# A change to a kernel

A Trainium2 kernel in raw Bass. Each change is traced through the code before it is run; then its result is given, and at the end why.

## The inputs

From the reference program:

~~~python
D_MODEL = 2048
BATCH = 1
SEQ = 256
DEPTH = 1
ALPHA = (2.0 * DEPTH) ** 0.25
BETA = (8.0 * DEPTH) ** -0.25
LN_EPS = 1e-5
RMS_EPS = 1e-5
SSD_D_INNER = 2 * D_MODEL
SSD_HEAD_DIM = 64
SSD_N_HEADS = SSD_D_INNER // SSD_HEAD_DIM
SSD_N_GROUPS = 8
SSD_HEADS_PER_GROUP = SSD_N_HEADS // SSD_N_GROUPS
SSD_D_STATE = 128
SSD_CONV_W = 4
SSD_CONV_DIM = SSD_D_INNER + 2 * SSD_N_GROUPS * SSD_D_STATE
SSD_CHUNK = 128
GLA_N_HEADS = 4
GLA_D_KEY = D_MODEL // 2
GLA_D_VALUE = D_MODEL
GLA_HEAD_K = GLA_D_KEY // GLA_N_HEADS
GLA_HEAD_V = GLA_D_VALUE // GLA_N_HEADS
GLA_GATE_RANK = 16
GLA_GATE_NORMALIZER = 16.0
GLA_CHUNK = 64
D_FF = 4 * D_MODEL
IN_SPLIT_SIZES = (SSD_D_INNER, SSD_CONV_DIM, SSD_N_HEADS, GLA_D_KEY, GLA_D_KEY, GLA_D_VALUE, GLA_D_VALUE, GLA_GATE_RANK, D_MODEL, D_MODEL)
D_IN_PROJ = SSD_D_INNER + SSD_CONV_DIM + SSD_N_HEADS + 2 * GLA_D_KEY + 2 * GLA_D_VALUE + GLA_GATE_RANK + 2 * D_MODEL
_first_inputs = first_inputs
DEPTH_2 = 2
GRID_W = 64
def setup_inputs(seed=0):
    out = dict(first_inputs(seed))
    for name, value in second_inputs(seed + 1).items():
        if name != "x":
            out[name + "_2"] = value
    return out
def setup_inputs(seed=0):
    import zlib
    import numpy as np
    out = dict(_drawn_inputs(seed))
    spreads = {}
    factors = {'norm_pre_2': 4.485,
     'norm_post_2': 6.879,
     'a_q_norm_2': 8.0,
     'a_k_norm_2': 8.0,
     'b_q_norm_2': 8.0,
     'b_kv_norm_2': 8.0,
     'c_rpb_2': 8.0}
    for name, (base, spread) in spreads.items():
        noise = np.random.default_rng([zlib.crc32(name.encode()), seed]).standard_normal(out[name].shape)
        drawn = base * np.exp(spread * noise) if base else spread * noise
        out[name] = __import__('jax').numpy.asarray(drawn.astype(out[name].dtype))
    for name, factor in factors.items():
        out[name] = (out[name] * factor).astype(out[name].dtype)
    return out
~~~

## The kernel

This version passes the check below. Parts that the changes do not touch are left out, as marked.

~~~python
from contextlib import ExitStack
import numpy as np
import concourse.bass as bass
import concourse.mybir as mybir
F32 = mybir.dt.float32
F32R = mybir.dt.float32r
ALU = mybir.AluOpType
ACT = mybir.ActivationFunctionType
AX = mybir.AxisListType.X
P = 128
S = 256
NT = S // P
D = 2048
KT = D // P
QK = 2
BLK = 512
NB = D // BLK
RAW_RING = 4
SPLIT_RING = 8
# ... lines 20 to 25 left out
SSD_IN = 2 * D
SSD_G, SSD_HG, SSD_P, SSD_N = 8, 8, 64, 128
SSD_H = SSD_G * SSD_HG
# ... lines 29 to 34 left out
GLA_H, GLA_K, GLA_V, GLA_C, GLA_R = 4, 256, 512, 64, 16
# ... lines 36 to 38 left out
COL_XBC = SSD_IN
COL_BC = COL_XBC + SSD_IN
COL_DT = COL_XBC + SSD_IN + 2 * SSD_G * SSD_N
COL_Q = COL_DT + SSD_H
COL_K = COL_Q + GLA_H * GLA_K
COL_V = COL_K + GLA_H * GLA_K
COL_G = COL_V + D
# ... lines 46 to 51 stand in the diff
B_QL, B_KVL, B_ROPE = 512, 256, 64
GRID = 64
ROWS = S // GRID
WIN_R, WIN_C = 8, 16
# ... lines 56 to 71 left out
DR = 2 * ROWS - 1
# ... lines 73 to 115 left out
        self.number, self.first, self.weight, self.x0, self.kts, self.n = number, first, weight, x0, kts, n
        self.kind, self.info, self.every = kind, info, every
        self.half = number % 2
        self.pieces = max(1, kts // QK)
        self.per = min(QK, kts)
        self.last = first + self.pieces - 1
        self.order, self.tiles = list(range(self.pieces)), None
        self.before, self.ends, self.flush = [], False, False
        self.halved, self.own, self.turns = {}, None, {}
    def tile(self, q, k):
        n = self.order[q] * QK + k
        return self.tiles[n] if self.tiles else self.x0 + n
# ... lines 128 to 151 left out
class Beside:
    def __init__(self, stages, sides):
        self.stages, self.coming, self.running = stages, list(sides), []
    def reach(self, p, every):
        while self.coming and self.coming[0][0] <= p:
            at, name, info = self.coming.pop(0)
            self.running.append([at, at, self.stages[name](*info)])
        for one in list(self.running):
            while one[1] <= p:
                after = next(one[2], "over")
                if after == "over":
                    self.running.remove(one)
                    break
                one[1] = p + every if after is None else one[0] + after
# ... lines 166 to 172 left out
def flat(ap):
    return ap.rearrange("p a b -> p (a b)")
# ... lines 175 to 185 left out
def tokens(t):
    return slice(t * P, (t + 1) * P)
# ... lines 188 to 191 left out
def weight_at(w, col, n):
    w = w.rearrange("(k p) n -> p k n", p=P)
    kts = min(QK, w.shape[1])
    return lambda q: [w[:, q * kts:(q + 1) * kts, col:col + n]]
def schedule(i):
    blocks, sides = [], []
    def block(weight, x0, kts, n, kind, *info, every=2):
        first = blocks[-1].last + 1 if blocks else 0
        blocks.append(Block(len(blocks), first, weight, x0, kts, n, kind, info, every))
        return blocks[-1]
    def beside(b, name, *info, at=None):
        sides.append((b.first + (b.every - 1 if at is None else at), name, info))
    def edge_of(n, last):
        left = HALVED
        for b in reversed(last):
            b.own = n
            for q in range(b.pieces - 1, -1, -1):
# ... lines 209 to 212 left out
        if n < 3:
            last[-1].turns[last[-1].pieces - 1, 1] = (n, 0)
    def edge_into(n, b):
        for q in range(2 * HALVED):
            b.halved[q] = ("begin", n, q // HALVED)
# ... lines 218 to 228 stand in the diff
    for g in range(SSD_G):
        into(COL_XBC + g * BLK)
        into(COL_Z + g * BLK)
# ... lines 232 to 238 stand in the diff
    at = SSD_FIRST + SSD_G * SSD_PACE
    sides.append((at, "gla_begin", ()))
    for h in range(GLA_H):
        sides.append((at + 6 + h * GLA_PACE, "gla", (h,)))
    beside(blocks[-1], "lower", at=0)
    upper = [KT + k if k < KT else k - KT for k in range(2 * KT)]
    for h in range(NB):
        b = block(weight_at(i["w_ssd_branch"][0], h * BLK, BLK), 0, 2 * KT, BLK, "ssd_branch", h, every=1)
        b.tiles = upper
    b.order = b.order[KT // QK:] + b.order[:KT // QK]
    beside(b, "heads_o", at=0)
    b.ends = True
    for j in range(NB):
        b = block(weight_at(i["w_gla_branch"][0], j * BLK, BLK), 0, KT, BLK, "gla_branch", j)
        if j == 0:
            beside(b, "sum_begins", 0)
# ... lines 255 to 275 left out
    for l in range(LAYERS):
# ... lines 277 to 298 left out
        for col in (C2_BG, C2_Q, C2_K, C2_V, C2_G):
# ... lines 300 to 304 left out
        first = A_H + B_H
# ... lines 306 to 318 left out
def emit(nc, ctx, values, i, out):
# ... lines 320 to 331 left out
    def scratch(name, shape):
        return nc.dram_tensor(name, shape, F32, kind="Internal").ap()
    raw = sb("raw", [P, RAW_RING, QK, BLK])
    w_hi = sb("w_hi", [P, SPLIT_RING, QK, BLK], F32R)
    w_lo = sb("w_lo", [P, SPLIT_RING, QK, BLK], F32R)
    x_hi = sb("x_hi", [P, 2 * KT, S], F32R)
    x_lo = sb("x_lo", [P, 2 * KT, S], F32R)
    drained = sb("stage", [P, 2, NT, BLK])
    arena = sb("arena", [P, 14080])
    ident = sb("ident", [P, P])
    columns = sb("columns", [P, LAYERS, KT])
    bank = [ctx.enter_context(nc.psum_tensor(f"bank{b}", [P, BLK], F32)) for b in range(8)]
    class Room:
        def __init__(self, at=0):
# ... lines 346 to 353 left out
            if len(shape) == 3:
                a = a.rearrange("p (a b c) -> p a b c", a=shape[0], b=shape[1])
            return a
# ... lines 357 to 363 stand in the diff
    proj, proj2 = rows(dram["proj"]), rows(dram["proj2"])
    gated = rows(scratch("gated", [S, D]))
    heads_y = turned_scratch("heads_y", SSD_G - SSD_UPPER)
    heads_o = turned_scratch("heads_o", GLA_H)
    hidden_by_feature = [turned_scratch(f"hidden{f}", NB - 1) for f in range(FF // D)]
    by_feature = {("proj", COL_BC + j * BLK): None for j in range(2 * SSD_G * SSD_N // BLK)}
    by_feature.update({("proj", COL_Q + j * BLK): None for j in range(2 * GLA_H * GLA_K // BLK)})
    by_feature.update({("proj2", col): None for col in (C2_Q, C2_K)})
    by_feature = {at: turned_scratch(f"{at[0]}_{at[1]}", 1)[0] for at in by_feature}
    skew = scratch("skew", [C_H * DR, GRID, P])
    decays = scratch("decays", [NT * SSD_H, P])
    blocks, sides = schedule(i)
    places = [(b, q) for b in blocks for q in range(b.pieces)]
    landed = [tally(f"raw{n}_landed", 16) for n in range(RAW_RING)]
    split_hi = tally("split_hi")
    split_lo = tally("split_lo")
    summed = tally("summed")
    drain_act = tally("drain_act")
    drain_dve = tally("drain_dve")
    stored = [tally(f"stored{n}", 16) for n in range(2)]
    branch_out = [tally(f"branch{n}_out", 16) for n in range(2)]
    load = [tally(f"load{n}", 16) for n in range(4)]
# ... lines 386 to 390 left out
    columns_in = tally("columns_in", 16)
# ... lines 392 to 394 left out
    ident_in = tally("ident_in", 16)
# ... lines 396 to 401 left out
    side_out = tally("side_out", 16)
# ... lines 403 to 405 left out
    shared = stage("shared", "pe act dve pool")
# ... lines 407 to 411 left out
    edge = stage("edge")
# ... lines 413 to 418 left out
    def sent_off(c):
        return (branch_out if c.kind == "ssd_branch" else stored)[c.half][c.number]
    def last_store(b, half):
        done = [c for c in blocks[:b.number + 1] if c.half == half and c.kind in ("dram", "shared_in", "ssd_branch")]
        return done[-1] if done else None
# ... lines 424 to 435 stand in the diff
    TAB = 10
    DT, AA, CS, EC, DW, DD = 0, 2, 4, 6, 8, 9
    tab = room(TAB, SSD_H)
    tri, ones = room(P), room(P)
    t_a, t_b, t_c = room(NT, SSD_H), room(NT, SSD_H), room(NT, SSD_H)
    alog, dt_bias = room(SSD_H), room(SSD_H)
# ... lines 442 to 459 left out
    lowt = room(S)
# ... lines 461 to 465 left out
    gk = room(NT, GLA_K)
# ... lines 467 to 490 left out
    junk = drained[:, :, :, :].rearrange("p a t n -> p (a t n)")
# ... lines 492 to 540 left out
    def tensor():
        pe = nc.tensor
        def turn(b, source, n=4):
            for k in range(n):
                op = pe.transpose(bank[b][:, k * P:(k + 1) * P], source[:, k * P:(k + 1) * P], ident[:, :])
            return op
        def zeros(n):
            for _ in range(n):
                pe.matmul(bank[7][:, 0:P], drained[:, 1, 0, 0:P], drained[:, 1, 0, 0:P], start=True, stop=True)
        def at_start():
            pe.wait_ge(*start.dve["zeros"])
# ... lines 552 to 580 stand in the diff
            n2 = NT * SSD_H
            pe.matmul(bank[4][:, 0:n2], tri, flat(tab[:, AA:AA + 2, :]), start=True, stop=True)
            pe.wait_ge(*shared.pool["ones"])
# ... lines 584 to 587 left out
            pe.transpose(bank[6][:, 0:P], flat(tab[:, CS:CS + 2, :]), ident[:, :]).then_inc(*shared.pe("cst"))
# ... lines 589 to 617 left out
        def gla_head(h):
            yield GLA_STEP["gk"]
            if h == 0:
                pe.wait_ge(*load[2]["low"])
# ... lines 622 to 628 left out
            op.then_inc(*gla.pe("gk", h))
            yield GLA_STEP["cs"]
            pe.wait_ge(*gla.dve["gk", h])
# ... lines 632 to 662 left out
        def nothing(*_):
            yield
# ... lines 665 to 670 left out
        def latents(l):
            for n, at in ((1, 4), (0, 10)):
                x, _, w, tiles = la.parts[n]
# ... lines 674 to 685 left out
        def attend(key, at, q_of, k_of, value, probs, pt, gate, rotated=None):
# ... lines 687 to 732 left out
        def grouped(l, u):
# ... lines 734 to 754 left out
        def neighbour(l):
            key = (l, "c", 0)
            yield from attend(key, UNIT_STEP["scores"], lambda h: nu.qt[:, h, :], lambda h: nu.kt[:, h, :],
# ... lines 758 to 764 stand in the diff
                j = b.info[0]
                for t in range(NT):
                    if j:
# ... lines 768 to 770 left out
            if b.kind == "hidden" and b.info[1] == NB - 1:
                f, j = b.info
                for t in range(NT):
                    pe.wait_ge(*(hidden.dve["lo", f - 1, j, t] if f else edge.dve["lo", 0, 4 + t]))
                    pe.wait_ge(*drain_dve[b.number])
                    turn(4 + t, hid[:, b.half, t, :]).then_inc(*hidden.pe("turned", f, j, t))
        def factor_ready(b, q, ts):
# ... lines 778 to 799 left out
            if b.kind == "gla_branch" and b.info[0] == 0 and q % 2 == 0:
                pe.wait_ge(*merge.dve["o_lo", 2 * k + 1])
            if b.kind == "dram" and b.info[0] == "latent" and b.info[1] in (0, 2 * BLK) and q == 0:
                pe.wait_ge(*unit.dve["latent_lo", b.info[2], 1 if b.info[1] else 0, 1])
        def stream():
            beside = Beside(stages, sides)
            for b, q, ts in in_turn(blocks):
                p = b.first + q
                r = p % SPLIT_RING
# ... lines 809 to 811 left out
                if q == 0 and ts[0] == 0:
                    for name, *info in b.before:
                        for _ in stages[name](*info):
# ... lines 815 to 824 stand in the diff
                for k in range(b.per):
                    xk = b.tile(q, k)
                    for t in ts:
                        if p < FINE:
                            pe.wait_ge(*(split_lo[p] if k else start.dve["w_lo", p]))
                        a, z_ = q == 0 and k == 0, q == b.pieces - 1 and k == b.per - 1
                        o = bank[2 * b.half + t][:, 0:b.n]
                        pe.matmul(o, x_hi[:, xk, tokens(t)], w_lo[:, r, k, 0:b.n], start=a, stop=False)
                        pe.matmul(o, x_hi[:, xk, tokens(t)], w_hi[:, r, k, 0:b.n], start=False, stop=False)
                        op = pe.matmul(o, x_lo[:, xk, tokens(t)], w_hi[:, r, k, 0:b.n], start=False, stop=z_)
                if ts[-1] == 0:
                    if q == b.pieces - 1:
                        op.then_inc(*tail(b.number))
                    continue
                op.then_inc(*summed(p))
                if p == 0:
                    zeros(FILL)
                if b.number and q == b.drain_at and not (blocks[b.number - 1].flush or blocks[b.number - 1].own is not None):
# ... lines 843 to 850 left out
    def scalar():
        act = nc.scalar
        A = act.activation
        def convert(p):
            b, q = places[p]
            act.wait_ge(*landed[p % RAW_RING][p])
            if p >= SPLIT_RING:
                act.wait_ge(*summed[p - SPLIT_RING])
            A(w_hi[:, p % SPLIT_RING, 0:b.per, 0:b.n], raw[:, p % RAW_RING, 0:b.per, 0:b.n], ACT.Copy).then_inc(
                *split_hi(p))
        def split_input(p):
            pair = slice(p * QK, (p + 1) * QK)
            act.wait_ge(*load[p % 4]["x", p])
            A(x_hi[:, pair, :], xin[:, pair, :], ACT.Copy).then_inc(*start.act("hi", p))
# ... lines 865 to 867 left out
        def all_stored(b):
            for s in both_landed(b):
                act.wait_ge(*s)
# ... lines 871 to 878 left out
        def at_start():
            for p in range(AHEAD):
                split_input(p)
                if p >= FINE:
                    convert(p)
                    continue
                act.wait_ge(*first_in[p][()])
                A(w_hi[:, p, 0, :], raw[:, p, 0, :], ACT.Copy).then_inc(*start.act("w_hi", p))
                act.wait_ge(*second_in[p][()])
                A(w_hi[:, p, 1, :], raw[:, p, 1, :], ACT.Copy).then_inc(*split_hi(p))
            act.dma_start(ident[:, :], i["identity"]).then_inc(*ident_in())
            yield
        def ssd_shared():
            yield 2
            act.wait_ge(*start.dve["lo", KT // QK - 1])
            act.dma_start(tri, i["causal"]).then_inc(*load[0]("tri"))
# ... lines 895 to 900 stand in the diff
            A(alog, alog, ACT.Exp).then_inc(*shared.act("a"))
            yield 14
            act.wait_ge(*shared.dve["cs"])
# ... lines 904 to 908 left out
            A(flat(t_b), bank[6][:, 0:P], ACT.Copy).then_inc(*shared.act("cst"))
            act.wait_ge(*shared.act.now)
            act.dma_start(decays, flat(t_b)).then_inc(*side_out("decays"))
        def ssd_group(g):
            if g == 0:
                all_stored(start_of["dram", "proj", COL_XBC])
                act.wait_ge(*side_out["decays"])
# ... lines 916 to 919 left out
            for c in range(CONV_T):
                block, at = divmod((c * SSD_G + g) * P, BLK)
# ... lines 922 to 924 left out
            act.dma_start(dec.rearrange("p t h n -> p t (h n)"),
                          bass.AP(decays.tensor, g * SSD_HG * P, [[0, P], [SSD_H * P, NT], [1, SSD_HG * P]])).then_inc(
# ... lines 927 to 939 left out
            for c in range(CONV_T):
                A(cv[:, c, :], ut[:, c, 0:S], ACT.Copy, scale=cw[:, c, 0:1]).then_inc(*ssd.act("first", g, c))
# ... lines 942 to 963 left out
            A(cross, bank[4][:, S:S + P], ACT.Copy).then_inc(*ssd.act("cross", g))
# ... lines 965 to 971 left out
            act.dma_start(z, proj[:, :, COL_Z + g * CH:COL_Z + (g + 1) * CH]).then_inc(*load[1]("ssd", g))
# ... lines 973 to 988 left out
            else:
                act.wait_ge(*ssd.dve["out", g])
                turned_store(act.dma_start, heads_y[g - SSD_UPPER], xt, lambda: side_out("heads_y", g))
        def turned_lower():
            def fetch(n):
                act.dma_start(halves[n % 2], turned_rows(heads_y[n])).then_inc(*half_in[n % 2](n))
            act.wait_ge(*side_out["heads_y", SSD_G - 1])
# ... lines 996 to 1002 stand in the diff
                for t in range(NT):
                    yield LOWER_FIRST + 3 * n + t
                    m = 2 * n + t
                    act.wait_ge(*turned.dve["turned", m])
                    if t == 0:
                        act.wait_ge(*summed[end - KT // QK + 2 * n + 1])
# ... lines 1009 to 1011 left out
                    fetch(n + 2)
        def gla_begin():
            act.wait_ge(*ssd.dve["out", SSD_G - 1])
# ... lines 1015 to 1022 stand in the diff
            act.dma_start(gkw[GLA_R:GLA_R + 1, :, :].rearrange("p h k -> p (h k)"), i["gla_gk_b"]).then_inc(
                *load[2]("low"))
            act.dma_start(gnw, row_of(i["gla_norm_w"][0], GLA_V)).then_inc(*load[2]("low"))
            yield
        def gla_head(h):
# ... lines 1028 to 1030 left out
            all_stored(start_of["dram", "proj", COL_G])
            for to, at, n in ((g_q, COL_Q, GLA_K), (g_k, COL_K, GLA_K)):
                block, c = divmod(h * n, BLK)
                act.dma_start(to, turned_rows(by_feature["proj", at + block * BLK])[:, c // P:(c + n) // P, :]).then_inc(
                    *load[3]("gla", h))
            act.dma_start(g_v, proj[:, :, COL_V + h * GLA_V:COL_V + (h + 1) * GLA_V]).then_inc(*load[0]("gla", h))
            yield GLA_STEP["gk"]
# ... lines 1038 to 1040 left out
            A(flat(gk), flat(e3), ACT.Ln).then_inc(*gla.act("ln", h))
            act.wait_ge(*gla.act.now)
            A(flat(e1), flat(gk), ACT.Exp, scale=-1.0).then_inc(*gla.act("inverse", h))
            yield GLA_STEP["qk"] + 1
            all_stored(start_of["dram", "proj", COL_G + h * BLK])
            act.dma_start(g_g, proj[:, :, COL_G + h * GLA_V:COL_G + (h + 1) * GLA_V]).then_inc(*load[1]("gla", h))
# ... lines 1047 to 1059 left out
            A(att[0:GLA_C, 0:NT, GLA_C:P], bank[4][0:GLA_C, 0:S].rearrange("p (t n) -> p t n", t=NT)[:, :, GLA_C:P],
              ACT.Copy).then_inc(*gla.act("inner", h))
            A(att[:, NT, :], bank[4][:, 2 * P:3 * P], ACT.Copy).then_inc(*gla.act("cross", h))
# ... lines 1063 to 1076 left out
        def turn_heads_o():
            act.wait_ge(*side_out["heads_o", GLA_H - 1])
# ... lines 1079 to 1083 left out
            for n in range(NB):
                for t in range(NT):
# ... lines 1086 to 1088 left out
                    act.wait_ge(*summed[begin + 2 * n + 1])
                    high(4 + k % 4, 4 * n, t).then_inc(*merge.act("o_hi", k))
        def gate_of(gate, grow, j, which):
            at = COL_GATE + which * D + j * BLK
            act.dma_start(gate, proj[:, :, at:at + BLK]).then_inc(*mix_in[which](j))
# ... lines 1094 to 1134 left out
        def edge_stage(n):
# ... lines 1136 to 1202 left out
        def make_skew(l):
# ... lines 1204 to 1211 left out
        def latents(l):
            act.dma_start(la.gq, row_of(i["b_q_norm_2"][l], B_QL)).then_inc(*load[0]("latents", l))
            act.dma_start(la.gkv, row_of(i["b_kv_norm_2"][l], B_KVL)).then_inc(*load[0]("latents", l))
            for n, at in ((1, 0), (0, 8)):
                x, _, w, tiles = la.parts[n]
# ... lines 1217 to 1231 left out
        def out_of_banks(key, to, banks, width):
            heads = to.shape[1]
            act.wait_ge(*unit.pe[key])
            for h in range(0, heads, 2):
                n = min(2, heads - h)
                A(to[0:width, h:h + n, :], bank[banks[h // 2]][0:width, 0:n * S].rearrange("p (h n) -> p h n", h=n),
                  ACT.Copy).then_inc(*unit.act(*((key[0] + "t",) if key[0] in "qk" else (key[0],)), *key[1:]))
        def attend(key, at, probs, pt, scale, of_bias, gate, gate_col, x0):
# ... lines 1240 to 1248 left out
            def take_probs(t):
                act.wait_ge(*unit.pe["turned_probs", *key, t])
                for n in range(2):
                    A(pt[:, 2 * n:2 * n + 2, :], bank[4 + n][:, :].rearrange("p (h n) -> p h n", h=2),
                      ACT.Copy).then_inc(*unit.act("pt", *key, t))
# ... lines 1254 to 1269 left out
        def fetch_gate(key, gate, col):
            all_stored(start_of["dram", "proj2", col // BLK * BLK if col < C2_CQ else col, key[0]])
            act.dma_start(gate, proj2[:, :, col:col + UW]).then_inc(*gate_in(*key))
        def grouped(l, u):
# ... lines 1274 to 1277 left out
            else:
                act.wait_ge(*unit.pe["latent", l, 0, NT - 1])
                act.wait_ge(*unit.dve["latent_lo", l, 0, NT - 1])
                act.wait_ge(*side_out["skew", l])
# ... lines 1282 to 1287 left out
            if u == 0:
                act.dma_start(ga.gq, row_of(i["a_q_norm_2"][l], HD)).then_inc(*load[0]("unit", *key))
                act.dma_start(ga.gk, row_of(i["a_k_norm_2"][l], HD)).then_inc(*load[0]("unit", *key))
# ... lines 1291 to 1318 left out
        def neighbour(l):
# ... lines 1320 to 1322 left out
            for to, at in ((nu.q, C2_Q), (nu.k, C2_K)):
                all_stored(start_of["dram", "proj2", at, l])
                act.dma_start(to, turned_rows(by_feature["proj2", at])).then_inc(*load[3]("unit", *key))
            all_stored(start_of["dram", "proj2", C2_V, l])
# ... lines 1327 to 1332 stand in the diff
        def hidden_turned(f, j):
            half = j % 2
            act.wait_ge(*hidden_out[half][f, j])
# ... lines 1336 to 1339 left out
            if j == 0:
                act.wait_ge(*summed[start_of["hidden", f, 0].first - 1])
            for t in range(NT):
                act.wait_ge(*hidden.dve["turned", f, j, t])
# ... lines 1344 to 1350 stand in the diff
                act.wait_ge(*edge.act["root", 1 + b.info[-1], "hs"])
                return {"scale": hs[:, 0, :]}
            return {}
        def result(b):
            before = store_before(b)
# ... lines 1356 to 1369 stand in the diff
                n, l = b.info
                act.wait_ge(*summed[b.last])
                x, _, w, _ = la.parts[n]
                if n:
                    A(kr[:, 0, :], bank[2 * b.half][:, w:b.n], ACT.Copy, **scaled(b))
                A(x[:, 0, :], bank[2 * b.half][:, 0:w], ACT.Copy, **scaled(b)).then_inc(*drain_act(b.number))
            if b.kind == "ssd_branch":
                h = b.info[0]
                sigmoid(s_gate, 0, h)
            if b.kind == "gla_branch":
                j = b.info[0]
                sigmoid(m_gate, 1, j)
                for t in range(NT):
                    act.wait_ge(*merge.pe["turned", j, t])
                    if j == 0 and t == 0:
                        act.wait_ge(*summed[start_of["gla_branch", 0].first - 1])
# ... lines 1386 to 1393 left out
        def squares_of(b):
            what, j, _ = b.info
            act.wait_ge(*drain_dve[b.number])
# ... lines 1397 to 1401 left out
        def store(b):
            if b.kind == "ssd_branch":
                h = b.info[0]
                act.wait_ge(*drain_dve[b.number])
                act.dma_start(gated[:, :, h * BLK:(h + 1) * BLK], drained[:, b.half, :, :]).then_inc(
# ... lines 1407 to 1409 left out
        def stream():
            beside = Beside(stages, sides)
            for b in blocks:
# ... lines 1413 to 1415 left out
                for q in range(b.pieces):
# ... lines 1417 to 1423 left out
                    if b.number and q == b.drain_at and not (blocks[b.number - 1].flush or blocks[b.number - 1].own is not None):
# ... lines 1425 to 1437 left out
    def vector():
        dve = nc.vector
        TT, STT, TS = dve.tensor_tensor, dve.scalar_tensor_tensor, dve.tensor_scalar
        def convert(p):
            b, q = places[p]
            dve.wait_ge(*split_hi[p])
            TT(w_lo[:, p % SPLIT_RING, 0:b.per, 0:b.n], raw[:, p % RAW_RING, 0:b.per, 0:b.n],
               w_hi[:, p % SPLIT_RING, 0:b.per, 0:b.n].bitcast(F32), ALU.subtract).then_inc(*split_lo(p))
        def split_input(p):
            pair = slice(p * QK, (p + 1) * QK)
            dve.wait_ge(*start.act["hi", p])
            TT(x_lo[:, pair, :], xin[:, pair, :], x_hi[:, pair, :].bitcast(F32), ALU.subtract).then_inc(
# ... lines 1450 to 1455 left out
        def root_of(st, key, to, sums, n, eps):
            TS(to, sums, 1.0 / n, eps, ALU.mult, ALU.add).then_inc(*st.dve("mean", *key))
            dve.wait_ge(*st.dve.now)
            dve.reciprocal(to, to).then_inc(*st.dve("recip", *key))
        def log1p_exp(st, key, to, x, e, u):
            STT(e, x, -1.0, x, ALU.mult, ALU.max).then_inc(*st.dve("abs", *key))
            dve.wait_ge(*st.act[("exp", *key)])
            TS(u, e, 1.0, None, ALU.add).then_inc(*st.dve("u", *key))
            dve.wait_ge(*st.dve.now)
            STT(e, u, -1.0, e, ALU.add, ALU.subtract).then_inc(*st.dve("e", *key))
# ... lines 1466 to 1473 left out
        def at_start():
            dve.memset(drained[:, 1, 0, 0:P], 0.0).then_inc(*start.dve("zeros"))
            for p in range(AHEAD):
                split_input(p)
                if p >= FINE:
                    convert(p)
                    continue
                dve.wait_ge(*start.act["w_hi", p])
                TT(w_lo[:, p, 0, :], raw[:, p, 0, :], w_hi[:, p, 0, :].bitcast(F32), ALU.subtract).then_inc(
                    *start.dve("w_lo", p))
                dve.wait_ge(*split_hi[p])
# ... lines 1485 to 1497 stand in the diff
            STT(dts, flat(t_a), 0.0, dts, ALU.max, ALU.add).then_inc(*shared.dve("dt"))
            dve.wait_ge(*shared.dve.now)
            dve.wait_ge(*shared.act["a"])
# ... lines 1501 to 1505 left out
            dve.tensor_copy(flat(tab[:, CS:CS + 2, :]), bank[4][:, 0:NT * SSD_H]).then_inc(*shared.dve("cs"))
            dve.wait_ge(*shared.dve.now)
            TT(alog, bank[5][:, 0:SSD_H], tab[:, CS, :], ALU.subtract).then_inc(*shared.dve("left"))
            dve.wait_ge(*shared.act["left"])
            TT(tab[:, DW, :], tab[:, DT, :], alog, ALU.mult).then_inc(*shared.dve("dw"))
        def ssd_group(g):
# ... lines 1512 to 1521 left out
            def conv(tiles):
                for c in tiles:
                    dve.wait_ge(*ssd.act["first", g, c])
                for w in range(1, CONV_W):
                    for c in tiles:
                        if w > 1:
                            dve.wait_ge(*ssd.dve["conv", g, w - 1, c])
                        STT(cv[:, c, :], ut[:, c, w:w + S], cw[:, c, w:w + 1], cv[:, c, :], ALU.mult,
                            ALU.add).then_inc(*ssd.dve("conv", g, w, c))
            def tap(w):
# ... lines 1532 to 1534 left out
                if w:
# ... lines 1536 to 1538 left out
                    TT(xt, xt, u, ALU.add).then_inc(*ssd.dve("tap", g, w))
                    return
                if g > SSD_UPPER:
                    dve.wait_ge(*side_out["heads_y", g - 1])
# ... lines 1543 to 1546 left out
                TT(xt, xt, wide(tap_b.unsqueeze(1), [P, NT, CH]), ALU.add).then_inc(*ssd.dve("tap", g, 0))
# ... lines 1548 to 1744 left out
        def edge_stage(n):
# ... lines 1746 to 1786 left out
            def low(m):
# ... lines 1788 to 1879 left out
        def make_skew(l):
# ... lines 1881 to 1884 left out
        def latents(l):
# ... lines 1886 to 1901 left out
        def rope(x, heads, n, cos, sin, tmp, done, to=None, into=lambda a: a):
# ... lines 1903 to 1975 left out
        def grouped(l, u):
# ... lines 1977 to 2016 left out
        def neighbour(l):
# ... lines 2018 to 2024 left out
            for t in range(NT):
                bt = nu.bias[:, t, :].rearrange("p (h n) -> p h n", h=C_H)
                TT(bt, bt, wide(nu.mask[:, t, :].unsqueeze(1), [P, C_H, S]), ALU.add).then_inc(
# ... lines 2028 to 2037 left out
        def hidden_turned(f, j):
# ... lines 2039 to 2041 left out
            for t in range(NT):
# ... lines 2043 to 2046 left out
                turn(by_tile(bank[6 + t]), hid_in[half][:, :, tokens(t)]).then_inc(*hidden.dve("turned", f, j, t))
            yield 3
            for t in range(NT):
                dve.wait_ge(*hidden.act["hi", f, j, t])
                lower(6 + t, KT + 4 * j, t).then_inc(*hidden.dve("lo", f, j, t))
        def nothing(*_):
# ... lines 2053 to 2059 stand in the diff
                dve.wait_ge(*edge.act["root", 1 + b.info[-1], "hs"])
                return TS(to, sums, hs[:, 1, :], None, ALU.mult)
            return dve.tensor_copy(to, sums)
        def result(b):
# ... lines 2064 to 2073 stand in the diff
            if b.kind == "latent_in":
                n, l = b.info
                x, _, w, _ = la.parts[n]
                if n:
                    out_of_bank(b, kr[:, 1, :], bank[2 * b.half + 1][:, w:b.n])
                dve.wait_ge(*drain_act[b.number])
                out_of_bank(b, x[:, 1, :], bank[2 * b.half + 1][:, 0:w]).then_inc(*drain_dve(b.number))
            if b.kind == "ssd_branch":
                h = b.info[0]
                sigmoid(s_gate, s_grow, 0, h)
                if before:
                    dve.wait_ge(*sent_off(before))
                dve.wait_ge(*merge.act["gate", 0, h, NT - 1])
                for t in range(NT):
                    op = TT(drained[:, b.half, t, :], bank[2 * b.half + t][:, :], s_gate[:, t, :], ALU.mult)
                op.then_inc(*drain_dve(b.number))
            if b.kind == "gla_branch":
# ... lines 2091 to 2097 left out
                op.then_inc(*drain_dve(b.number))
                dve.wait_ge(*drain_dve.now)
                dve.wait_ge(*other_in[j])
                for t in range(NT):
                    TT(merged[:, b.half, t, :], merged[:, b.half, t, :], other[:, t, :], ALU.add).then_inc(
# ... lines 2103 to 2106 left out
            if b.kind == "hidden":
# ... lines 2108 to 2117 left out
                op.then_inc(*drain_dve(b.number))
# ... lines 2119 to 2121 left out
            if b.kind == "sum":
                what, j, add = b.info
# ... lines 2124 to 2129 left out
                if what[0] == "rest" and j == 0:
                    dve.wait_ge(*drain_dve.now)
                if what[0] == "down" and what[1]:
                    dve.wait_ge(*drain_dve.now)
# ... lines 2134 to 2137 left out
                op.then_inc(*drain_dve(b.number))
                if what in (("mix",), ("down", FF // D - 1)):
                    dve.wait_ge(*drain_dve.now)
# ... lines 2141 to 2145 left out
        def stream():
            beside = Beside(stages, sides)
            for b in blocks:
# ... lines 2149 to 2151 left out
                for q in range(b.pieces):
# ... lines 2153 to 2157 left out
                    if b.number and q == b.drain_at and not (blocks[b.number - 1].flush or blocks[b.number - 1].own is not None):
                        result(blocks[b.number - 1])
                    beside.reach(p, b.every)
                if b.ends:
                    beside.finish()
# ... lines 2163 to 2165 left out
    def gpsimd():
        pool = nc.gpsimd
        for l in range(LAYERS):
            pool.dma_start(drained[l * KT:(l + 1) * KT, 1, 1, 0:P],
                           i["norm_pre_2"][l].rearrange("(k p) -> k p", p=P)).then_inc(*columns_in(l))
        pool.wait_ge(*start.dve["zeros"])
        for r in range(CONV_W - 1):
            pool.dma_start(before_proj[r, COL_XBC:COL_XBC + SSD_IN].rearrange("(a n) -> a n", n=P),
                           drained[0:SSD_IN // P, 1, 0, 0:P]).then_inc(*zeros_out(r))
        pool.wait_ge(*start.dve["lo", KT // QK - 1])
        pool.memset(ones, 1.0).then_inc(*shared.pool("ones"))
# ... lines 2177 to 2186 stand in the diff
                    continue
                to = rows(dram[b.info[0]])[:, :, b.info[1]:b.info[1] + b.n]
                pool.dma_start(to, drained[:, b.half, :, 0:b.n]).then_inc(*stored[b.half](b.number))
        def biases(l):
            pool.wait_ge(*unit.pe["turned_out", l, "b", 0, NT - 1])
            pool.wait_ge(*unit.dve["out_lo", l, "b", 0, NT - 1])
            pool.wait_ge(*side_out["skew", l])
            pool.dma_start(nu.mask, rows(i["window"])).then_inc(*bias_in(l))
            for r in range(ROWS):
                half = slice((r % 2) * GRID, (r % 2 + 1) * GRID)
                for hh in range(C_H):
                    pool.dma_start(nu.bias[half, r // 2, hh * S:(hh + 1) * S].rearrange("p (a b) -> p a b", a=ROWS),
                                   bass.AP(skew.tensor, (hh * DR + ROWS - 1 - r) * GRID * P + GRID - 1,
                                           [[P - 1, GRID], [GRID * P, ROWS], [1, GRID]])).then_inc(*bias_in(l))
        def residual(l):
# ... lines 2202 to 2204 left out
            first = start_of["sum", ("rest", l), 0, True].first
            for at, j, weights in RESIDUAL[l]:
                pool.wait_ge(*summed[first + at])
# ... lines 2208 to 2214 left out
        for b in blocks:
            if b.kind == "hidden" and b.info[1] < NB - 1:
                f, j = b.info
                pool.wait_ge(*drain_dve[b.number])
# ... lines 2219 to 2226 left out
    def sync():
        sp = nc.sync
        for p, (b, q) in enumerate(places):
            slot = p % RAW_RING
            if p >= RAW_RING:
                sp.wait_ge(*split_lo[p - RAW_RING])
# ... lines 2233 to 2235 left out
            col = 0
            for part in b.weight(b.order[q]):
# ... lines 2238 to 2242 left out
                sp.dma_start(raw[:, slot, 0:b.per, col:col + width], part).then_inc(*landed[slot](p))
                col += width
        for m in RESULT:
            c, t = CHUNKS[m]
            cols = slice(c * BLK, (c + 1) * BLK)
            sp.wait_ge(*edge.dve["y", 1 + LAYERS, m])
# ... lines 2249 to 2256 left out
def constants():
# ... lines 2258 to 2263 left out
        half = n // 2
# ... lines 2265 to 2272 left out
    col = tok % GRID
    first = np.clip(col - WIN_C // 2, 0, GRID - WIN_C)[:, None]
# ... lines 2275 to 2306 left out
~~~

## The check

Each version is built for the chip and then run in the instruction-level simulator with its race detector on. The run must end, and the outputs must be finite and agree with the reference within bounds. A version can fail by a data race, a semaphore race, a deadlock, NaN or inf, wrong values, a read of memory that it has not written, or a refusal by the build. The simulator fills memory that was never written with NaN and refuses most reads of bytes that still belong to an earlier tile.

## Change 1, to the kernel above

~~~diff
--- before.py
+++ after.py
@@ -46,6 +46,8 @@
 COL_GK = COL_G + D
 COL_GATE = COL_GK + GLA_R
 N_IN = COL_GATE + 2 * D
+SMALL = SSD_H + GLA_R
+EARLY = (BLK - SMALL) // 2
 LAYERS = 2
 HD = 128
 A_H, A_KV, B_H, C_H = 8, 2, 4, 4
@@ -218,11 +220,12 @@
         for m, at in enumerate(((0, 0), (2, 0), (3, 0), (1, 1), (3, 1), (5, 0), (4, 1))):
             b.turns[at] = (n, m + 1)
     w_in = i["w_in"][0]
-    def into(col, every=1):
-        return block(weight_at(w_in, col, BLK), 0, KT, BLK, "dram", "proj", col, every=every)
-    w_dt, w_gk = weight_at(w_in, COL_DT, SSD_H), weight_at(w_in, COL_GK, GLA_R)
+    def into(col, every=1, n=BLK):
+        return block(weight_at(w_in, col, n), 0, KT, n, "dram", "proj", col, every=every)
+    w_dt, w_gk = weight_at(w_in, COL_DT, SSD_H), weight_at(w_in, COL_GK, GLA_R + EARLY)
     into(COL_BC).before = [("start",)]
-    block(lambda q: w_dt(q) + w_gk(q), 0, KT, SSD_H + GLA_R, "shared_in")
+    block(lambda q: w_dt(q) + w_gk(q), 0, KT, SMALL + EARLY, "shared_in", "proj", COL_GATE, every=1)
+    beside(blocks[-1], "columns", at=0)
     beside(into(COL_BC + BLK), "shared", at=0)
     for j in range(2, 2 * SSD_G * SSD_N // BLK):
         into(COL_BC + j * BLK)
@@ -232,7 +235,8 @@
         into(COL_Q + g * BLK)
     for j in range((COL_GK - COL_G) // BLK):
         into(COL_G + j * BLK)
-    for j in range(2 * NB):
+    into(COL_GATE + EARLY, n=BLK - EARLY)
+    for j in range(1, 2 * NB):
         into(COL_GATE + j * BLK)
     for g in range(SSD_G):
         sides.append((SSD_FIRST + g * SSD_PACE, "ssd", (g,)))
@@ -357,7 +361,7 @@
     before_proj = scratch("proj", [CONV_W - 1 + S, N_IN])
     dram = {
         "proj": before_proj[CONV_W - 1:, :],
-        "shared": scratch("shared", [SSD_H + GLA_R, S]),
+        "shared": scratch("shared", [GLA_R, S]),
         "proj2": scratch("proj2", [S, N_IN2]),
         "latent": scratch("latent", [S, 2048]),
     }
@@ -424,12 +428,11 @@
     def store_before(b):
         return last_store(blocks[b.number - 1], b.half) if b.number else None
     def drained_by(b):
-        if b.kind == "shared_in":
-            return drain_act[b.number]
         return drain_dve[b.number] if b.own is None else edge.dve["sum", b.own, b.info[1], NT - 1]
     start_of = {}
     for b in blocks:
         start_of.setdefault((b.kind, *b.info), b)
+    shared_block = start_of["shared_in", "proj", COL_GATE]
     room = Room()
     xin = room(KT, S)
     room = Room()
@@ -552,29 +555,19 @@
             zeros(WARM)
             pe.wait_ge(*start.dve["lo", 0])
             yield
-        def shared_columns(b, q):
-            p = b.first + q
-            r = p % SPLIT_RING
-            pe.wait_ge(*split_lo[p])
-            o = bank[2 * b.half][0:b.n, 0:S]
-            for k in range(b.per):
-                xk = b.tile(q, k)
-                a, z_ = q == 0 and k == 0, q == b.pieces - 1 and k == b.per - 1
-                pe.matmul(o, w_lo[:, r, k, 0:b.n], x_hi[:, xk, :], start=a, stop=False)
-                pe.matmul(o, w_hi[:, r, k, 0:b.n], x_hi[:, xk, :], start=False, stop=False)
-                op = pe.matmul(o, w_hi[:, r, k, 0:b.n], x_lo[:, xk, :], start=False, stop=z_)
-            op.then_inc(*summed(p))
+        def norm_columns():
+            pe.wait_ge(*ident_in[()])
+            pe.wait_ge(*columns_in[LAYERS - 1])
+            n = LAYERS * KT
+            pe.transpose(bank[6][:, P:P + n], drained[0:n, 1, 1, 0:P], ident[0:n, 0:n]).then_inc(*shared.pe("columns"))
+            yield
         def ssd_shared():
             yield 5
-            pe.wait_ge(*ident_in[()])
-            pe.wait_ge(*drain_act[start_of["shared_in",].number])
-            for t in range(NT):
-                op = pe.transpose(bank[6][:, t * SSD_H:(t + 1) * SSD_H], drained[0:SSD_H, 1, 0, tokens(t)],
-                                  ident[0:SSD_H, 0:SSD_H])
-            pe.wait_ge(*columns_in[LAYERS - 1])
-            n = LAYERS * KT
-            op = pe.transpose(bank[6][:, P:P + n], drained[0:n, 1, 1, 0:P], ident[0:n, 0:n])
-            op.then_inc(*shared.pe("dt"))
+            pe.wait_ge(*drain_dve[shared_block.number])
+            pe.wait_ge(*shared.dve["columns"])
+            for t in range(NT):
+                op = pe.transpose(bank[6][0:GLA_R, tokens(t)], drained[:, 1, t, SSD_H:SMALL], ident[:, :])
+            op.then_inc(*shared.pe("gk"))
             yield 13
             pe.wait_ge(*shared.dve["aa"])
             pe.wait_ge(*load[0]["shared"])
@@ -758,7 +751,7 @@
                               lambda h, kt: nu.v[:, kt, h * HD:(h + 1) * HD], nu.probs, nu.pt, nu.gate)
         stages = {"start": at_start, "shared": ssd_shared, "ssd": ssd_group, "lower": nothing,
                   "gla_begin": nothing, "gla": gla_head, "heads_o": nothing, "sum_begins": nothing, "norm_weights": nothing,
-                  "edge": nothing, "skew": nothing, "latents": latents, "grouped": grouped,
+                  "edge": nothing, "skew": nothing, "latents": latents, "grouped": grouped, "columns": norm_columns,
                   "latent_unit": latent_unit, "neighbour": neighbour, "post_begins": nothing, "hidden": nothing}
         def result(b):
             if b.kind == "gla_branch":
@@ -815,10 +808,6 @@
                             pass
                     if b.number >= 2:
                         pe.wait_ge(*drained_by(blocks[b.number - 2]))
-                if b.kind == "shared_in":
-                    shared_columns(b, q)
-                    beside.reach(p, b.every)
-                    continue
                 factor_ready(b, q, ts)
                 if ts[0] == 0 and p >= FINE:
                     pe.wait_ge(*split_lo[p])
@@ -895,6 +884,13 @@
             act.dma_start(dt_bias, row_of(i["ssd_dt_bias"][0], SSD_H)).then_inc(*load[0]("dt_bias"))
             act.dma_start(alog, row_of(i["ssd_A_log"][0], SSD_H)).then_inc(*load[0]("alog"))
             act.dma_start(tab[:, DD, :], row_of(i["ssd_D"][0], SSD_H)).then_inc(*load[0]("shared"))
+            yield 6
+            act.wait_ge(*shared.pe["gk"])
+            A(drained[0:GLA_R, 1, :, SMALL + EARLY:SMALL + EARLY + P],
+              bank[6][0:GLA_R, 0:S].rearrange("p (t n) -> p t n", t=NT), ACT.Copy).then_inc(*shared.act("gk"))
+            act.wait_ge(*shared.act.now)
+            act.dma_start(dram["shared"].rearrange("p (t n) -> p t n", t=NT),
+                          drained[0:GLA_R, 1, :, SMALL + EARLY:SMALL + EARLY + P]).then_inc(*side_out("low"))
             yield 9
             log1p_exp(shared, (), flat(tab[:, DT:DT + 2, :]), flat(t_b), flat(t_c))
             act.wait_ge(*load[0]["shared"])
@@ -996,7 +992,7 @@
             act.wait_ge(*ssd.pe["off", SSD_G - 1])
             fetch(0)
             fetch(1)
-            all_stored(start_of["dram", "proj", COL_GATE])
+            all_stored(start_of["dram", "proj", COL_GATE + EARLY])
             gate_of(s_gate, s_grow, 0, 0)
             end = start_of["ssd_branch", 0].first
             for n in range(4):
@@ -1015,8 +1011,8 @@
             act.wait_ge(*ssd.pe["off", SSD_G - 1])
             act.wait_ge(*side_out["heads_y", SSD_G - 1])
             act.wait_ge(*turned.dve["ones"])
-            act.wait_ge(*stored[1][start_of["shared_in",].number])
-            act.dma_start(lowt[0:GLA_R, :], dram["shared"][SSD_H:SSD_H + GLA_R, :]).then_inc(*load[2]("low"))
+            act.wait_ge(*side_out["low"])
+            act.dma_start(lowt[0:GLA_R, :], dram["shared"]).then_inc(*load[2]("low"))
             for to, name in ((tri64, "causal64"), (most, "most64"), (least, "least64")):
                 act.dma_start(to, i[name]).then_inc(*load[2]("low"))
             act.dma_start(gkw[0:GLA_R, :, :].rearrange("p h k -> p (h k)"), i["gla_gk_w"][0]).then_inc(*load[2]("low"))
@@ -1327,6 +1323,8 @@
             act.dma_start(nu.v, proj2[:, :, C2_V:C2_V + UW]).then_inc(*load[0]("unit", *key))
             yield from attend(key, UNIT_STEP["scores"], nu.probs, nu.pt, HD ** -0.5, True, nu.gate, C2_G,
                               KT + A_H + B_H)
+        def nothing(*_):
+            yield
         def post_begins(l):
             all_stored(start_of["sum", ("rest", l), 0, True])
             yield
@@ -1344,7 +1342,7 @@
                 high(6 + t, KT + 4 * j, t).then_inc(*hidden.act("hi", f, j, t))
         stages = {"start": at_start, "shared": ssd_shared, "ssd": ssd_group, "lower": turned_lower,
                   "gla_begin": gla_begin, "gla": gla_head, "heads_o": turn_heads_o, "sum_begins": sum_begins, "norm_weights": norm_weights,
-                  "edge": edge_stage, "skew": make_skew, "latents": latents, "grouped": grouped,
+                  "edge": edge_stage, "skew": make_skew, "latents": latents, "grouped": grouped, "columns": nothing,
                   "latent_unit": latent_unit, "neighbour": neighbour, "post_begins": post_begins, "hidden": hidden_turned}
         def scaled(b):
             if b.kind == "latent_in" or b.info[0] == "proj2":
@@ -1356,14 +1354,14 @@
             if b.kind == "shared_in":
                 act.wait_ge(*summed[b.last])
                 act.wait_ge(*zeros_out[CONV_W - 2])
-                A(drained[0:b.n, b.half, 0, 0:S], bank[2 * b.half][0:b.n, 0:S], ACT.Copy).then_inc(
-                    *drain_act(b.number))
+                A(drained[:, b.half, 0, 0:b.n], bank[2 * b.half][:, 0:b.n], ACT.Copy).then_inc(*drain_act(b.number))
             if b.kind == "dram":
                 act.wait_ge(*summed[b.last])
                 if before:
                     act.wait_ge(*sent_off(before))
                     if before.kind == "shared_in":
-                        act.wait_ge(*shared.pe["dt"])
+                        act.wait_ge(*side_out["low"])
+                        act.wait_ge(*shared.dve["t_a", NT - 1])
                 A(drained[:, b.half, 0, 0:b.n], bank[2 * b.half][:, 0:b.n], ACT.Copy, **scaled(b)).then_inc(
                     *drain_act(b.number))
             if b.kind == "latent_in":
@@ -1485,13 +1483,16 @@
                 TT(w_lo[:, p, 1, :], raw[:, p, 1, :], w_hi[:, p, 1, :].bitcast(F32), ALU.subtract).then_inc(
                     *split_lo(p))
             yield
+        def norm_columns():
+            yield 2
+            dve.wait_ge(*shared.pe["columns"])
+            dve.tensor_copy(flat(columns[:, :, :]), bank[6][:, P:P + LAYERS * KT]).then_inc(*shared.dve("columns"))
         def ssd_shared():
             yield 9
             dve.wait_ge(*load[0]["shared"])
-            dve.wait_ge(*shared.pe["dt"])
-            for t in range(NT):
-                TT(t_a[:, t, :], bank[6][:, t * SSD_H:(t + 1) * SSD_H], dt_bias, ALU.add).then_inc(*shared.dve("t_a", t))
-            dve.tensor_copy(flat(columns[:, :, :]), bank[6][:, P:P + LAYERS * KT]).then_inc(*shared.dve("columns"))
+            dve.wait_ge(*drain_dve[shared_block.number])
+            for t in range(NT):
+                TT(t_a[:, t, :], drained[:, 1, t, 0:SSD_H], dt_bias, ALU.add).then_inc(*shared.dve("t_a", t))
             dve.wait_ge(*shared.dve.now)
             dts = flat(tab[:, DT:DT + 2, :])
             log1p_exp(shared, (), dts, flat(t_a), flat(t_b), flat(t_c))
@@ -2053,7 +2054,7 @@
             yield
         stages = {"start": at_start, "shared": ssd_shared, "ssd": ssd_group, "lower": turned_lower,
                   "gla_begin": gla_begin, "gla": gla_head, "heads_o": turn_heads_o, "sum_begins": nothing, "norm_weights": nothing,
-                  "edge": edge_stage, "skew": make_skew, "latents": latents, "grouped": grouped,
+                  "edge": edge_stage, "skew": make_skew, "latents": latents, "grouped": grouped, "columns": norm_columns,
                   "latent_unit": latent_unit, "neighbour": neighbour, "post_begins": nothing, "hidden": hidden_turned}
         def out_of_bank(b, to, sums):
             if b.kind == "latent_in" or b.info[0] == "proj2":
@@ -2064,10 +2065,14 @@
             before = store_before(b)
             dve.wait_ge(*summed[b.last])
             if b.kind == "shared_in":
-                return
+                dve.wait_ge(*drain_act[b.number])
+                dve.tensor_copy(drained[:, b.half, 1, 0:b.n], bank[2 * b.half + 1][:, 0:b.n]).then_inc(
+                    *drain_dve(b.number))
             if b.kind == "dram":
                 if before:
                     dve.wait_ge(*sent_off(before))
+                    if before.kind == "shared_in":
+                        dve.wait_ge(*side_out["low"])
                 dve.wait_ge(*drain_act[b.number])
                 out_of_bank(b, drained[:, b.half, 1, 0:b.n], bank[2 * b.half + 1][:, 0:b.n]).then_inc(
                     *drain_dve(b.number))
@@ -2177,10 +2182,11 @@
         def sends(some):
             for b in some:
                 pool.wait_ge(*drain_act[b.number])
+                pool.wait_ge(*drain_dve[b.number])
                 if b.kind == "shared_in":
-                    pool.dma_start(dram["shared"], drained[0:b.n, b.half, 0, 0:S]).then_inc(*stored[b.half](b.number))
+                    pool.dma_start(proj[:, :, COL_GATE:COL_GATE + EARLY], drained[:, b.half, :, SMALL:b.n]).then_inc(
+                        *stored[b.half](b.number))
                     continue
-                pool.wait_ge(*drain_dve[b.number])
                 if b.info[:2] in by_feature:
                     turned_store(pool.dma_start, by_feature[b.info[:2]], drained[:, b.half, :, :],
                                  lambda: stored[b.half](b.number))
~~~

### Trace

1. The diff, hunk by hunk.
- Constants: `SMALL` = 64 + 16 = 80, `EARLY` = (512 − 80)//2 = 216.
- `schedule`: block 1 (`shared_in`) becomes 296 columns, `every=1`, with info `("proj", COL_GATE)`; a side "columns" starts at its first piece.
- The first gate block becomes 296 columns from `COL_GATE + EARLY`.
- DRAM `shared` shrinks to [16, 256].
- `drained_by` drops its special case; `shared_block` is new.
- PE: `shared_columns` goes; `norm_columns` writes `bank[6][:, 128:160]`; `ssd_shared` transposes 16 columns per token tile into `bank[6][0:16, 0:256]`.
- ACT: copies that into `drained[0:16, 1, :, 296:424]` and stores it on `side_out("low")`; `gla_begin` and `result` wait on it; `nothing` is new.
- DVE: `norm_columns`, `t_a` read from `drained`, a `shared_in` drain from bank 3, a wait on `low`.
- Pool: `sends` waits on both drains and stores columns 80:296 to `proj`.

2. Weights and shapes. `w_dt` yields 64 columns and `w_gk` 16 + 216 = 232, together 296 = `SMALL + EARLY`. `COL_GATE = COL_GK + GLA_R`, so columns 80:296 of the block are gate columns 0:216. The gate block of `BLK - EARLY` = 296 columns starts at 216 and ends at 512; `range(1, 2 * NB)` continues at 512. There is no gap or overlap. `sp` advances `col += width` for the two parts, and `convert` covers `0:b.n`. Block 1 now takes the ordinary matmul path into banks 2 and 3, `[128, 296]` each, within a 2 KiB bank.

3. Does block 1's drain overwrite the staging in `drained[:, 1]`? Pool put zeros at `[.., 1, 0, 0:P]` and norm weights at `[0:32, 1, 1, 0:P]`. ACT waits `zeros_out[CONV_W - 2]` before writing t = 0. DVE writes t = 1 after `summed[15]`. PE's `norm_columns` starts at p = 8, so its transpose precedes piece 15 in the PE stream. The Trainium skill's TensorE page says matmuls start and complete in program order, so `summed[15]` covers that read. It closes.

4. Bank 6 reuse. `norm_columns` writes columns 128:160; DVE at p = 10 copies them after `shared.pe["columns"]`. PE at p = 16 + 5 = 21 overwrites 0:256 on partitions 0:16 only after `pe.wait_ge(*shared.dve["columns"])`. ACT reads after `shared.pe["gk"]`. The later `cst` write follows PE's wait on `shared.dve["aa"]`, which rests on `log1p_exp` results that ACT produces after the gk copy. All three handovers are ordered.

5. Can the new chain hang? Yields are offsets from the start: `one[1] = ... one[0] + after`. In the printed lines ACT acts at 18, 22, 25, 30; PE at 21, 29; DVE at 25. PE at 21 waits for `drain_dve[1]`, which DVE issues at block 2's `drain_at`, after `summed[15]` and `drain_act[1]`. The old PE wait at the same point needed ACT's drain at the same `drain_at`. ACT at 22 needs PE at 21, whose other operands were converted earlier. Block 3's drain at p = 32 + `drain_at` needs the low store from 22 and `t_a` from 25. No cycle appears; the value of `drain_at` is left out.

6. Drained contents. DVE's `t_a` reads t = 0, which ACT wrote, after `drain_dve[1]`; DVE waited for `drain_act` before that increment, so it is covered. The PE transpose rests on the same chain. ACT's copy goes to columns 296:424, which neither pool's store (80:296) nor `t_a` (0:64) touches. Block 3, the next with half 1, waits for pool's store, `side_out["low"]` and, on ACT, `t_a`; DVE waits for `t_a` itself, through `shared.dve.now`, before its own later write. No data race here.

7. Now the semaphore under the new store. ACT at p = 22 issues `act.dma_start(dram["shared"]..., ...).then_inc(*side_out("low"))`. `side_out` is one `tally("side_out", 16)`. Its next use is `act.dma_start(decays, flat(t_b)).then_inc(*side_out("decays"))`, further down the same function, after the printed `yield 14` (p = 30). So `low` is 16 and `decays` is 32. Is the low store waited for before `decays` is issued?

8. The printed ACT lines between the two: `log1p_exp`, `load[0]["shared"]`, the exp of `alog`, `shared.dve["cs"]`, the `cst` copy, `shared.act.now`. None awaits `side_out["low"]`. The new waits are in `result` for block 3 on ACT and DVE, and in `gla_begin`. Block 3 spans p = 24 to 31, so its result is taken in block 4, at p = 32 + `drain_at`, after p = 30. Block 2's result has half 0 and a `dram` predecessor, so it waits on nothing of `low`. Lines 904 to 908 are left out; a further yield there could move `decays` behind block 3's result, but none is printed.

9. With both DMAs outstanding, the wait for 16 can be met by a mixture. The Trainium skill's DMA page says each engine posts its own +1 when its data lands, and warns that two DMAs in flight sharing one semaphore let an earlier threshold pass too soon. Being issued from one ACT queue does not order completions either. So `act.wait_ge(*side_out["low"])` may pass while some low bytes are still unread from `drained[0:16, 1, :, 296:424]`, which block 3 then overwrites.

10. Does the surrounding code keep this rule elsewhere? `ssd_group(0)` waits `side_out["decays"]` before any `heads_y` store, and DVE waits `heads_y` of g − 1 before the next tap. Several `load[0]` transfers share a semaphore, but the printed wait is on the last name, `load[0]["shared"]`. Those waits need the complete total, while `low` is the first of two. The suspicion stands.

11. Remaining places. `gla_begin` waits `low` long after `decays` was awaited, so it reads `[16, 256]` whole. `turned_lower` waits through `all_stored` for `COL_GATE + EARLY` before it calls `gate_of`; the early store from block 1 precedes on its half. The new operands are legal: ACT and DVE read PSUM into SBUF, DMA touches only SBUF and DRAM.

12. Weighing. Values, shapes, bank handovers and buffer reuse close. What remains is the `low` wait on `side_out`, which the `decays` increments can also meet because nothing printed orders the two stores. A happens-before check should report it whatever the timing, ahead of the data race that could follow from it. The forecast is a semaphore race, with the left-out lines 904 to 908 as the main doubt.

Verdict before the run: it fails with a semaphore race (chance of passing: 20 in 100).

### Result

The version failed with a semaphore race.

~~~text
SemaphoreRace: Activation (I-16546) waits for semaphore $150 side_out >= 16, which can be met by Activation (I-16486) (incremented it to 16) and also by Activation (I-16533) (incremented it to 32): on hardware the wait may pass after either.
~~~

## Trying a fix

Steps 7 to 9 found it: `low` is I-16486, taking `side_out` ($150) to 16, and `decays` is I-16533, taking it to 32. The increment of `decays` must be ordered after that of `low`; one wait before `decays` is issued serves every waiter.

~~~diff
--- before.py
+++ after.py
@@ -905,4 +905,5 @@
             A(flat(t_b), bank[6][:, 0:P], ACT.Copy).then_inc(*shared.act("cst"))
             act.wait_ge(*shared.act.now)
+            act.wait_ge(*side_out["low"])
             act.dma_start(decays, flat(t_b)).then_inc(*side_out("decays"))
         def ssd_group(g):
~~~

With only `low` counted before the new wait, 16 means its whole store has landed. The increment to 32 then follows those 16, so the waits in `result` on ACT and DVE and the one in `gla_begin` are safe too. The store of `low` needs nothing from `decays`, so the wait cannot close a cycle, and no semaphore is added. What remains is a second fault hidden by the first, perhaps in left-out lines about `drain_at` or store ordering. A pass is likely. Chance of passing: 86 in 100.

The patched version passed the check.

The pass confirms that the one added wait clears the reported race and that no second fault or deadlock showed in the simulator; the patched version was not run on a chip. The patch cures the fault and keeps the whole change. It gives up a possible overlap: ACT can no longer issue `decays` while the `low` store is in flight.

## Why change 1 failed

The rule comes from the Trainium skill's DMA page: engines post their +1s separately, so two DMAs in flight on one semaphore can meet the earlier threshold too soon. Before the change the block's low columns were stored by Pool on `stored[1]` and awaited there, so `decays` had no `low` increment before it on `side_out`. The outputs could be wrong on a chip too: block 3's drain could overwrite `drained[0:16, 1, :, 296:424]` while the store still reads it (not run).

The trace in hindsight. The forecast before the first run was right. Steps 7 to 9 decided it.

Step 6 is false where it says "No data race here": that order leans on `side_out["low"]`, which in the failing version does not prove the store has finished; step 9 corrected it. The patched version has that order, because `decays` is issued only after `low` has been awaited. Step 3 is false where it says that Pool put the zeros at `[.., 1, 0, 0:P]`: DVE writes them with `dve.memset(drained[:, 1, 0, 0:P], 0.0)`, and Pool only sends them to `before_proj`; the step's conclusion stands, because ACT waits for those transfers through `zeros_out`.

Step 8 left lines 904 to 908 open; the message settles that nothing there orders the two increments. Step 5 rested on the left-out `drain_at`, and step 11's claim about the early store on the left-out `both_landed`. The patched version shows no deadlock.

To carry over. When a new DMA increments an existing semaphore, list the increments of that semaphore in issue order and the values that something waits for, those before the new one included. Unless the waiter has already awaited the complete total, each increment that a wait does not count must be ordered after that wait or after the increments that the wait counts. It is not enough that the wait stands before the data is used.
